# A change to a kernel

A Trainium2 kernel in raw Bass. Each change is traced through the code before it is run; then its result is given, and at the end why.

## The inputs

From the reference program:

~~~python
D_MODEL = 2048
BATCH = 1
SEQ = 256
DEPTH = 1
MEM_LEN = 256
RWKV_HEADS = 16
RWKV_HEAD_DIM = 64
RWKV_WIDTH = RWKV_HEADS * RWKV_HEAD_DIM
ATT_Q_HEADS = 16
ATT_KV_HEADS = 4
ATT_HEAD_DIM = 64
ATT_WIDTH = ATT_Q_HEADS * ATT_HEAD_DIM
ATT_KV_WIDTH = ATT_KV_HEADS * ATT_HEAD_DIM
MIX_WIDTH = RWKV_WIDTH + ATT_WIDTH
WINDOW = 128
BLOCK = 128
DECAY_RANK = 96
ICLR_RANK = 96
VRES_RANK = 64
GATE_RANK = 256
GN_EPS = 64e-5
RWKV_COLS = 3 * RWKV_WIDTH + 2 * DECAY_RANK + 2 * ICLR_RANK + GATE_RANK
IN_COLS = RWKV_COLS + ATT_WIDTH + 2 * ATT_KV_WIDTH
N_BUCKETS = 32
MAX_DISTANCE = 128
XATT_HEADS = 4
XATT_HEAD_DIM = 128
XATT_WIDTH = XATT_HEADS * XATT_HEAD_DIM
N_GROUPS = 4
EXPERTS_PER_GROUP = 8
TOP_K = 2
D_EXPERT = 512
EPS = 1e-6
NEG_INF = -1e30
kernel_name = "hymba_rwkv7_swa_hmoe_encoder"
~~~

The reference program's inputs, by name, type and shape:

~~~text
x: float32 [1, 256, 2048]
mem: float32 [1, 256, 2048]
w_in: float32 [1, 2048, 5248]
shift_prev: float32 [1, 3712]
shift_next: float32 [1, 3712]
decay_w0: float32 [1, 2, 1024]
decay_w2: float32 [1, 2, 96, 1024]
iclr_a0: float32 [1, 2, 1024]
iclr_a2: float32 [1, 2, 96, 1024]
gate_w2: float32 [1, 256, 1024]
vres_v0: float32 [0, 1024]
vres_w1: float32 [0, 1024, 64]
vres_w2: float32 [0, 64, 1024]
k_k: float32 [1, 1024]
k_a: float32 [1, 1024]
r_k: float32 [1, 1024]
ln_x_gain: float32 [1, 1024]
ln_x_bias: float32 [1, 1024]
att_sink: float32 [1, 16]
att_out_gain: float32 [1, 1024]
rel_bias_table: float32 [32, 16]
w_out: float32 [1, 2048, 2048]
norm_mix: float32 [1, 2048]
norm_xatt: float32 [1, 2048]
mem_norm: float32 [1, 2048]
xatt_wq: float32 [1, 2048, 512]
xatt_wk: float32 [1, 2048, 512]
xatt_wv: float32 [1, 2048, 512]
xatt_wo: float32 [1, 512, 2048]
norm_moe: float32 [1, 2048]
router_coarse_w: float32 [1, 2048, 4]
router_coarse_b: float32 [1, 4]
router_fine_w: float32 [1, 2048, 32]
router_fine_b: float32 [1, 4, 8]
expert_w_gate: float32 [1, 4, 8, 2048, 512]
expert_w_up: float32 [1, 4, 8, 2048, 512]
expert_w_down: float32 [1, 4, 8, 512, 2048]
final_norm: float32 [2048]
~~~

## The kernel

This version passes the check below. Parts that the changes do not touch are left out, as marked.

~~~python
import math
from contextlib import ExitStack
import numpy as np
import concourse.bass as bass
from concourse import mybir
F32 = mybir.dt.float32
I32 = mybir.dt.int32
ALU = mybir.AluOpType
ACT = mybir.ActivationFunctionType
AX = mybir.AxisListType
ds = bass.ds
P = 128
D, T, TB = 2048, 256, 2
KD = D // P
C = 1024
CT = C // P
DR = 96
CH = 64
NCH = T // CH
AH = 16
BAND = 3 * P
XH, XD = 4, 128
NE, NG, EPG, F = 32, 4, 8, 512
NR = NG + NE
EPS, GN_EPS = 1e-6, 64e-5
# ... lines 26 to 28 left out
SLOT = KD * F
ID, BO, MK, SU, ON, IO, SM, TV, DI, HB = 0, 128, 256, 768, 896, 1024, 1088, 1344, 1348, 1356
NCST = 1357
P_MIX, P_XATT, P_MEM, P_SP, P_SN = 0, 16, 32, 64, 94
P_W0, P_A0, P_KK, P_KA, P_RK, P_LG, P_LB, P_AG = (128 + n for n in (0, 16, 32, 40, 48, 56, 64, 72))
def constants():
# ... lines 35 to 53 left out
    bucket = np.where(r > 0, 16, 0) + np.where(n < 8, n, np.minimum(large, 15))
    onehot = (bucket[None, :] == np.arange(32)[:, None]).astype(np.float32)
    band = np.where(n <= P, 0.0, -1e30).astype(np.float32)[None, :].repeat(AH, 0)
    return {"cst": c, "bucket": onehot, "band": np.ascontiguousarray(band)}
class Chain:
# ... lines 59 to 65 left out
    def link(self, ins):
        self.add(ins)
        self.sync()
    def enter(self, i, per):
        self.before = self.base + self.n
        self.base, self.n = self.before + i * per, 0
# ... lines 72 to 75 left out
    def leave(self, per, times):
        assert self.n == per, (self.n, per)
        self.base, self.n = self.before + per * times, 0
def encoder(nc, a, out):
    with ExitStack() as ctx:
# ... lines 81 to 84 left out
        ring = sb("ring", [P, 3, SLOT])
        hnT = sb("hnT", [P, KD, T])
        tokA = sb("tokA", [P, TB, D])
        rkv = sb("rkv", [P, 24, T])
        sw = sb("sw", [P, 2, CT, T])
        aa = sb("aa", [P, 2, CT, T])
        gg = sb("gg", [P, CT, T])
        tmp = sb("tmp", [P, 2064])
        cst = sb("cst_sb", [P, NCST])
        prm = sb("prm", [P, 208])
        dprm = sb("dprm", [P, 40])
        st = sb("st", [P, 64])
        exps = sb("exps", [P, 32])
        ps = ctx.enter_context(nc.psum_tensor("ps", [P, 8, 512], F32))
        ident = cst[:, ID:ID + P]
        tokB = sw[:].rearrange("p z c t -> p z (c t)")
        ringf = ring[:].rearrange("p s n -> p (s n)")
        tokAf = tokA[:].rearrange("p b d -> p (b d)")
        rkvf = rkv[:].rearrange("p c t -> p (c t)")
        def slot_k(s, n=F):
            return ring[:, s, 0:KD * n].rearrange("p (k n) -> p k n", n=n)
# ... lines 106 to 110 left out
        lact = tmp[:, 0:1536].rearrange("p (i t) -> p i t", t=T)
        raw = tmp[:, 1536:2052].rearrange("p (i t) -> p i t", t=T + 2)
        qT = tokAf[:, 0:2048].rearrange("p (i t) -> p i t", t=T)
        kx = tokAf[:, 2048:3072].rearrange("p (g e t) -> p g e t", g=2, e=2)
# ... lines 115 to 150 stand in the diff
        (KKR, SQ, CS0, CS1, Q0, Q1, QA, E_R0, E_B0, E_A0, E_R1, E_B1, E_A1, KD0, KD1, BON) = range(16)
        memtok = aa[:].rearrange("p z c t -> p z (c t)")
        memT = rkv[:, 0:16, :]
        kxT = rkv[:, 16:20, :]
# ... lines 155 to 170 left out
        rows_of = tmp[:, 1600:1600 + NE].bitcast(I32)
        sidx = sb("sidx", [P, 1], I32)
        nblk = sb("nblk", [P, 1], I32)
        wrel = nc.dram_tensor("wrel", (AH, 512), F32)
        y_dram = nc.dram_tensor("y_dram", (4 * T, D // 2), F32)
# ... lines 176 to 198 stand in the diff
        ya_tr ya_ev rw_zero rw_sq rw_n2 rw_bonus_in rw_bon rw_q rw_exp rw_prep rw_n2e rw_y0e rw_gram rw_mask rw_vp rw_x0
        rw_x0ev rw_xm rw_xa rw_pt rw_pte rw_tr rw_pne rw_rh rw_tt rw_tte rw_y0 rw_s rw_se rw_ys rw_yp
        rw_mu rw_dsq rw_var rw_out op_mm op_add xk_mm xk_ev xs_mm xs_max xs_exp xs_p xs_tr xs_trev xo_mm xo_ev
        xw_mm xw_add r_mm r_m r_pos r_posok r_oh r_ohv r_tab r_tabok r_cnt r_cntv
        m_gate m_sil m_up m_hg m_tr m_xe m_htr m_hT m_dn m_ya m_yv fin_h fin_sq fin_o sidx_ok rows_out pool_step""".split()
        S = {n: sem(n) for n in names}
        block = ctx.enter_context(nc.Block())
        def rows(eng, part, done="par_in"):
# ... lines 207 to 216 left out
            for i, r, src in todo[part::3]:
                eng.dma_start(praw[r:r + src.shape[0], i, 0:src.shape[1]], src).then_inc(S[done], 16)
        @block.sync
        def _(sp):
            xv = a["x"].rearrange("(b p) d -> p b d", p=P)
            sp.dma_start(tokA[:], xv).then_inc(S["x_in"], 16)
            for n in range(19):
                s = where[n]
                src, w = stream[n]
                dst = slot_d(s) if w == D else slot_k(s, w)
                if uses[n] > 1:
                    sp.wait_ge(used[s], uses[n] - 1)
                if n == 1:
                    rows(sp, 1)
                if n == 2:
# ... lines 232 to 238 stand in the diff
                        for e in range(2):
                            sp.dma_start(d[:, :, e], v[:, :, e]).then_inc(landed[s], 16)
                else:
                    sp.dma_start(dst, src).then_inc(landed[s], 16)
            def weights(s, name, e):
                if s == S_DOWN:
                    dst = slot_d(s).rearrange("p (h c) n -> p h (c n)", h=2)
                    src = a[name][ds(e, 1)].rearrange("o (h p c) n -> p (o h) (c n)", h=2, p=P)
                else:
                    dst = ring[:, s, :]
                    src = a[name][ds(e, 1)].rearrange("o (p k) n -> p (o k n)", p=P)
                sp.dma_start(dst, src).then_inc(landed[s], 16)
# ... lines 251 to 278 left out
        def _(pool):
            pool.memset(praw[:, :, :], 0.0).then_inc(S["praw_zero"], 1)
            pool.memset(raw[:, :, 0:1], 0.0)
            pool.memset(raw[:, :, T + 1:T + 2], 0.0).then_inc(S["raw_zero"], 1)
            pool.memset(exps[:, 0:8], 0.0)
# ... lines 284 to 302 stand in the diff
            pool.wait_ge(S["hn_tr"], 16)
            for dst, g in ((gain_moe, "norm_moe"), (gain_fin, "final_norm")):
                pool.dma_start(dst, bass.AP(tensor=a[g].tensor, offset=0, ap=[[0, P], [1, D]])).then_inc(S["gain_in"], 16)
            pool.wait_ge(S["xs_tr"], 4)
            pool.dma_start(wr[:, :, 0:NG], a["wc"].rearrange("(p k) n -> p k n", p=P)).then_inc(S["route_in"], 16)
            pool.dma_start(wr[:, :, NG:NR], a["wf"].rearrange("(p k) n -> p k n", p=P)).then_inc(S["route_in"], 16)
            pool.dma_start(rb[:, 0:NG], bass.AP(tensor=a["bc"].tensor, offset=0, ap=[[0, P], [1, NG]])).then_inc(S["route_in"], 16)
            pool.dma_start(rb[:, NG:NR], bass.AP(tensor=a["bf"].tensor, offset=0, ap=[[0, P], [1, NE]])).then_inc(S["route_in"], 16)
            for n in ("sidx_ok", "rows_out"):
                pool.sem_inc(S[n], 1)
            def scatter(e, j):
                pool.tensor_copy(sidx[:], rows_of[:, ds(e, 1)]).then_inc(S["sidx_ok"], 1)
# ... lines 315 to 324 left out
            with pool.Fori(0, blocks) as b:
                pool.wait_ge(S["r_cnt"], b + 1)
                pool.sem_inc(S["pool_step"], 1)
                with pool.Fori(0, NE) as e:
# ... lines 329 to 335 stand in the diff
        def _(act):
            ac = Chain(act, S["act_chain"])
            A = nc.scalar.activation
            act.dma_start(cst[:], a["cst"]).then_inc(S["cst_in"], 16)
            rows(act, 0)
            act.dma_start(dw2, a["decay_w2"].rearrange("z r c -> r z c")).then_inc(S["lora_in"], 16)
            act.dma_start(aw2, a["iclr_a2"].rearrange("z r c -> r z c")).then_inc(S["lora_in"], 16)
            act.dma_start(gw2, a["gate_w2"].rearrange("(k p) c -> p k c", p=P)).then_inc(S["lora_in"], 16)
            def squares(n, ready, value):
                src, junk = NORMS[n][0], NORMS[n][1]
                act.wait_ge(ready, value)
                for b in range(TB):
                    A(junk[:, b, :], src[:, b, :], ACT.Square, accum_out=stat(n, 0)[:, b:b + 1]).then_inc(S["sq_done"], 1)
            def std(n, turn_):
                act.wait_ge(S["var_done"], turn_)
                A(stat(n, 2), stat(n, 1), ACT.Sqrt).then_inc(S["std_done"], 1)
            def turned(n):
                dst, g = NORMS[n][3], NORMS[n][4]
                for k in range(2, KD, 4):
                    act.wait_ge(S["hn_tr"], KD // 2 * n + k // 2 + 1)
                    for c in (k, k + 1):
                        src = ps[:, k // 2, T * (c % 2):T * (c % 2) + T]
                        if g is None:
                            ins = A(dst[:, c, :], src, ACT.Copy)
                        else:
                            ins = A(dst[:, c, :], src, ACT.Copy, scale=prm[:, g + c:g + c + 1])
                    ins.then_inc(S["hn_ev_a"], 1)
            squares(0, S["x_in"], 16)
# ... lines 364 to 420 stand in the diff
                    act.wait_ge(S["rw_q"], p + 1)
                    A(ew[:, E_R0], ew[:, Q0], ACT.Exp, scale=-C0)
                    A(ew[:, E_B0], ew[:, Q0], ACT.Exp, scale=C0)
                    A(ew[:, E_A0], ew[:, QA], ACT.Exp, scale=-C0)
                    A(gam[:, 0:3], exps[:, 16:19], ACT.Exp, scale=-C0).then_inc(S["rw_exp"], 1)
                else:
                    A(ew[:, E_R1], ew[:, Q1], ACT.Exp, scale=-C0)
                    A(ew[:, E_B1], ew[:, Q1], ACT.Exp, scale=C0)
                    A(ew[:, E_A1], ew[:, CS1], ACT.Exp, scale=C0)
                    A(gam[:, 5:8], exps[:, 28:31], ACT.Exp, scale=-C0).then_inc(S["rw_exp"], 1)
            def key_norm(p):
                act.wait_ge(S["rw_n2e"], p + 1)
                A(ew[:, SQ], ew[:, SQ], ACT.Sqrt).then_inc(S["rw_nrm"], 1)
# ... lines 434 to 454 stand in the diff
                for g in range(4):
                    act.wait_ge(S["rw_x0"], 4 * p + g + 1)
                    even, odd = ps[:, 2 * g, :], ps[:, 2 * g + 1, :]
                    A(X[:, g, 0].rearrange("p e n -> p (e n)"), even[:, 0:P], ACT.Copy)
                    A(X[:, g, 1].rearrange("p e n -> p (e n)"), odd[:, 0:P], ACT.Copy)
# ... lines 460 to 464 left out
                for l in range(5):
                    for g in range(4):
                        act.wait_ge(S["rw_pt"], 20 * p + 4 * l + g + 1)
                        A(PT[:, g].rearrange("p e n -> p (e n)"), ps[:, 2 * g + 1, 0:T], ACT.Copy).then_inc(S["rw_pte"], 1)
# ... lines 469 to 506 left out
            for h in range(XH):
                act.wait_ge(S["xs_max"], h + 1)
                for b in range(TB):
                    k = 2 * h + b
                    A(xp[:, h, b, :], ps[:, 4 + h, T * b:T * b + T], ACT.Exp, bias=exps[:, 8 + k:9 + k], scale=XD ** -0.5,
                      accum_out=exps[:, 16 + k:17 + k]).then_inc(S["xs_exp"], 1)
# ... lines 513 to 565 left out
        def _(dve):
# ... lines 567 to 569 left out
            def rstd(n, width, eps, turn_):
                V.tensor_scalar(stat(n, 1), stat(n, 0), 1.0 / width, eps, ALU.mult, ALU.add).then_inc(S["var_done"], 1)
                dve.wait_ge(S["std_done"], turn_)
                dc.link(V.reciprocal(stat(n, 2), stat(n, 2)))
            def normed(n):
                src, _, dst, _, _ = NORMS[n]
# ... lines 576 to 588 left out
            def normed_moe(b):
# ... lines 590 to 594 left out
                V.scalar_tensor_tensor(by_tile, tokA[:, b, :].rearrange("p (q k) -> p q k", k=KD), stat(3, 2)[:, b:b + 1],
                                       gain_moe.rearrange("p (q k) -> p q k", k=KD), ALU.mult, ALU.mult).then_inc(S["fin_h"], 1)
            def turned(n):
                dst, g = NORMS[n][3], NORMS[n][4]
                for k in range(0, KD, 4):
                    dve.wait_ge(S["hn_tr"], KD // 2 * n + k // 2 + 1)
                    for c in (k, k + 1):
                        src = ps[:, k // 2, T * (c % 2):T * (c % 2) + T]
# ... lines 603 to 609 left out
            V.tensor_copy(prm[:, 0:208], ps[:, 7, 0:208]).then_inc(S["prm_ok"], 1)
            dve.wait_ge(S["prm_ok"], 1)
            turned(0)
# ... lines 613 to 666 stand in the diff
            dve.wait_ge(S["ya_done"], 16)
            for b in range(TB):
                y4 = ya[:, b, :].rearrange("p (h n) -> p h n", n=64)
                V.tensor_tensor(y4, y4, den[:, b, :].unsqueeze(2).broadcast_to([P, AH, 64]), ALU.mult).then_inc(S["ya_done"], 1)
# ... lines 671 to 679 left out
            def keys(p):
                dc.link(V.tensor_scalar(ew[:, KKR], tile_of(rkv, p + 8), of(P_KK, p), None, ALU.mult))
                V.tensor_tensor(ew[:, SQ], ew[:, KKR], ew[:, KKR], ALU.mult).then_inc(S["rw_sq"], 1)
# ... lines 683 to 710 left out
                V.scalar_tensor_tensor(ew[:, BON], ew[:, BON], of(P_RK, p), tile_of(rkv, p), ALU.mult, ALU.mult).then_inc(S["rw_bonus_in"], 1)
            def square_sums(src):
                V.tensor_scalar(ew[:, SQ], src, 1e-24, None, ALU.max).then_inc(S["rw_n2e"], 1)
            def bonus(p, src):
                dc.add(V.tensor_tensor(ew[:, BON], src, tile_of(rkv, p + 16), ALU.mult))
# ... lines 716 to 758 left out
            def pair_(p, first, last):
# ... lines 760 to 815 left out
                for g in range(4):
# ... lines 817 to 821 left out
                    V.scalar_tensor_tensor(TT[:, g, 0, :], ident, gam_now[:, 4 * z + c:4 * z + c + 1], ps[:, 2 * g + 1, 0:P], ALU.mult, ALU.add).then_inc(S["rw_tte"], 1)
# ... lines 823 to 827 left out
                if not last:
                    products_bk(p + 1, 1)
                    products_out(1)
                dc.sync()
                dve.wait_ge(S["rw_y0e"], p + 1)
# ... lines 833 to 864 stand in the diff
                dc.enter(i, PER)
                pair_(i + 1, False, False)
                dc.leave(PER, CT - 2)
            pair_(CT - 1, False, True)
# ... lines 869 to 876 left out
            dve.wait_ge(S["x2_in"], 16)
# ... lines 878 to 1015 left out
        def _(pe):
            mm = nc.tensor.matmul
            tr = nc.tensor.transpose
            pe.wait_ge(S["cst_in"], 16)
            pe.wait_ge(S["par_in"], 16 * 12)
            pe.wait_ge(S["par_in_pool"], 16 * 5)
# ... lines 1022 to 1024 left out
            def turn(n):
                src = NORMS[n][2]
# ... lines 1027 to 1032 left out
            def landing(n):
                pe.wait_ge(landed[where[n]], arrived[n])
            pe.wait_ge(S["prm_ok"], 1)
            pe.wait_ge(S["hn_done"], 1)
# ... lines 1037 to 1047 stand in the diff
                return lambda *x: n if x[0] == 0 else view[:, x[1], o:o + n]
# ... lines 1049 to 1066 stand in the diff
                q = slice(P * c, P * c + P)
                for z in range(2):
                    mm(ps[:, b0, T * z:T * z + T], dw2[:, z, q], lact[0:DR, z, :], start=True, stop=True)
                    mm(ps[:, b1, T * z:T * z + T], aw2[:, z, q], lact[0:DR, 2 + z, :], start=True, stop=True)
# ... lines 1071 to 1120 stand in the diff
                    pe.wait_ge(S["pt_ev"], i - 1)
# ... lines 1122 to 1128 stand in the diff
                pe.wait_ge(S["pt_ev"], i + 1)
                if i >= 2:
# ... lines 1131 to 1162 stand in the diff
                        pe.wait_ge(S["rw_yp"], p)
                    for i, keys_ in enumerate((BT, KT)):
                        for e in range(2):
                            q = slice(CH * e, CH * e + CH)
                            ins = mm(ps[:, 2 * g + e, T * i:T * i + T], keys_[q, z, P * b:P * b + P], AR[q, z, :, P * b:P * b + P],
# ... lines 1168 to 1260 left out
            for n in range(8):
# ... lines 1262 to 1264 left out
                for k in order:
# ... lines 1266 to 1270 left out
                    lhs = (gg[:, k, P * b:P * b + P] if k < CT else yaT[:, k - CT, P * b:P * b + P])
# ... lines 1272 to 1359 left out
            def half(x, k):
# ... lines 1361 to 1433 left out
~~~

## The check

Each version is built for the chip and then run in the instruction-level simulator with its race detector on. The run must end, and the outputs must be finite and agree with the reference within bounds. A version can fail by a data race, a semaphore race, a deadlock, NaN or inf, wrong values, a read of memory that it has not written, or a refusal by the build. The simulator fills memory that was never written with NaN and refuses most reads of bytes that still belong to an earlier tile.

## Change 1, to the kernel above

~~~diff
--- before.py
+++ after.py
@@ -115,36 +115,38 @@
         vtok = tokAf[:, 3072:3584].rearrange("p (b n) -> p b n", b=2)
         sht = tokAf[:, 3584:4096].rearrange("p (i t) -> p i t", t=T)
         praw = ring[:, 2, 0:256].rearrange("p (i n) -> p i n", i=2)
-        bias = ring[:, 2, 0:AH * BAND].rearrange("p (h j) -> p h j", h=AH)
-        prob = tmp[:, 0:1024].rearrange("p (i e j) -> p i e j", i=2, e=2)
-        probT = tmp[:, 1024:2048].rearrange("p (i e b q) -> p i e b q", i=2, e=2, b=2)
+        late = ring[:, 2, :]
+        bias = late[:, 0:4 * BAND].rearrange("p (i e j) -> p i e j", i=2, e=2)
+        prob = late[:, 1536:2560].rearrange("p (i e j) -> p i e j", i=2, e=2)
+        probT = late[:, 2560:3584].rearrange("p (i e b q) -> p i e b q", i=2, e=2, b=2)
         yaT = hnT[:, CT:KD, :]
         Vtok = hnT[:, 0:CT, :].rearrange("p c t -> p (c t)").rearrange("p (b n) -> p b n", b=2)
-        relw = ring[0:AH, 2, 6144:6656]
-        bucket = ring[0:32, 2, 6656:7168]
-        relT = ring[0:32, 2, 7168:7184]
-        band = ring[0:AH, 2, 7184:7696]
-        ya = ring[:, 1, 4096:6144].rearrange("p (b c) -> p b c", b=2)
-        yajunk = ring[:, 1, 6144:8192].rearrange("p (b c) -> p b c", b=2)
-        negm = ring[:, 2, 7696:7728].rearrange("p (b h) -> p b h", b=2)
-        den = ring[:, 2, 7728:7760].rearrange("p (b h) -> p b h", b=2)
-        skt = ring[:, 2, 7760:7792].rearrange("p (b h) -> p b h", b=2)
-        sinkb = tmp[:, 2048:2064]
-        W = ringf[:, SLOT:3 * SLOT]
-        AR = W[:, 0:1024].rearrange("p (z m t) -> p z m t", z=2, m=2)
-        BT = W[:, 2048:2560].rearrange("p (z t) -> p z t", z=2)
-        KT = W[:, 2560:3072].rearrange("p (z t) -> p z t", z=2)
-        BKh = W[:, 3072:4096].rearrange("p (m z t) -> p m z t", m=2, z=2)
-        GG = W[:, 4096:8192].rearrange("p (g e i m t) -> p g e i m t", g=4, e=2, i=2, m=2)
+        relw = late[0:AH, 3584:4096]
+        bucket = late[0:32, 4096:4608]
+        band = late[0:AH, 4608:5120]
+        relT = late[0:32, 5120:5136]
+        negm = late[:, 5136:5168].rearrange("p (b h) -> p b h", b=2)
+        den = late[:, 5168:5200].rearrange("p (b h) -> p b h", b=2)
+        skt = late[:, 5200:5232].rearrange("p (b h) -> p b h", b=2)
+        sinkb = late[:, 5232:5248]
+        yajunk = late[:, 0:2048].rearrange("p (b c) -> p b c", b=2)
+        ya = late[:, 5632:7680].rearrange("p (b c) -> p b c", b=2)
+        sht_late = late[:, 7680:8192].rearrange("p (i t) -> p i t", t=T)
+        early = ring[:, 1, :]
+        GG = early[:, 0:4096].rearrange("p (g e i m t) -> p g e i m t", g=4, e=2, i=2, m=2)
         GB, GK = GG[:, :, :, 0], GG[:, :, :, 1]
-        X = W[:, 8192:9216].rearrange("p (g m e n) -> p g m e n", g=4, m=2, e=2)
-        PT = W[:, 9216:10240].rearrange("p (g e n) -> p g e n", g=4, e=2)
-        PN = W[:, 10240:11264].rearrange("p (g e n) -> p g e n", g=4, e=2)
-        BKx = W[:, 11264:13312].rearrange("p (g c m n) -> p g c m n", g=4, c=2, m=2)
-        RH = W[:, 13312:13824].rearrange("p (g t) -> p g t", g=4)
-        TT = W[:, 13824:14848].rearrange("p (g c n) -> p g c n", g=4, c=2)
-        SS = W[:, 14848:15360].rearrange("p (z i n) -> p z i n", z=2, i=2)
-        Vp = W[:, 15360:15616].rearrange("p (b n) -> p b n", b=2)
+        X = early[:, 4096:5120].rearrange("p (g m e n) -> p g m e n", g=4, m=2, e=2)
+        PT = early[:, 5120:6144].rearrange("p (g e n) -> p g e n", g=4, e=2)
+        PN = early[:, 6144:7168].rearrange("p (g e n) -> p g e n", g=4, e=2)
+        TT = early[:, 7168:8192].rearrange("p (g c n) -> p g c n", g=4, c=2)
+        AR = late[:, 0:1024].rearrange("p (z m t) -> p z m t", z=2, m=2)
+        BT = late[:, 1024:1536].rearrange("p (z t) -> p z t", z=2)
+        KT = late[:, 1536:2048].rearrange("p (z t) -> p z t", z=2)
+        BKh = late[:, 2048:3072].rearrange("p (m z t) -> p m z t", m=2, z=2)
+        BKx = late[:, 3072:5120].rearrange("p (g c m n) -> p g c m n", g=4, c=2, m=2)
+        SS = late[:, 5120:5632].rearrange("p (z i n) -> p z i n", z=2, i=2)
+        Vp = late[:, 5632:5888].rearrange("p (b n) -> p b n", b=2)
+        RH = late[:, 7680:8192].rearrange("p (g t) -> p g t", g=4)
         nrm_ = tmp[:, 0:5 * T].rearrange("p (i t) -> p i t", t=T)
         Yp, DEV, VAR, DSQ, BNS = (nrm_[:, i] for i in range(5))
         ew = tokAf[:, 0:4096].rearrange("p (i t) -> p i t", t=T)
@@ -176,23 +178,24 @@
         w_in = a["w_in"].rearrange("(k p) n -> p k n", p=P)
         w_out = a["w_out"].rearrange("(k p) n -> p k n", p=P)
         RC = 3 * C
-        stream = [(w_in[:, :, RC:RC + 384], 384), (w_in[:, :, RC + 384:RC + 640], 256)]
+        RA = RC + 640
+        stream = [(w_in[:, :, RC:RC + 384], 384), (w_in[:, :, RC + 384:RC + 640], 256), (w_in[:, :, RA + C:RA + C + F], F)]
+        stream += [(w_in[:, :, RA + F * n:RA + F * n + F], F) for n in range(2)]
         stream += [(w_in[:, :, F * n:F * n + F], F) for n in range(6)]
-        stream += [(w_in[:, :, RC + 640 + F * n:RC + 640 + F * n + F], F) for n in range(3)]
         stream += [(w_out[:, :, F * n:F * n + F], F) for n in range(4)]
         stream += [(a[n].rearrange("(k p) n -> p k n", p=P), F) for n in ("xatt_wk", "xatt_wv", "xatt_wq")]
         stream += [(a["xatt_wo"].rearrange("(k p) n -> p k n", p=P), D)]
-        where = [n % 3 for n in range(11)] + [(n + 1) % 3 for n in range(11, 19)]
+        where = [0, 1, 2] + [(n + 1) % 2 for n in range(3, 11)] + [(n + 1) % 3 for n in range(11, 19)]
         uses = [where[:n + 1].count(where[n]) for n in range(19)]
         static = [where.count(s) for s in range(3)]
-        pieces = [8 if n in (8, 9) else 1 for n in range(19)]
+        pieces = [8 if n in (3, 4) else 1 for n in range(19)]
         arrived = [16 * sum(pieces[m] for m in range(n + 1) if where[m] == where[n]) for n in range(19)]
         begun = [max(arrived[n] for n in range(19) if where[n] == s) for s in range(3)]
         S_GATE, S_UP, S_DOWN = 2, 0, 1
         L_OUT, L_K, L_V, L_Q, L_O = 11, 15, 16, 17, 18
         landed = [sem(f"landed{s}") for s in range(3)]
         used = [sem(f"used{s}") for s in range(3)]
-        names = """x_in cst_in par_in par_in_pool lora_in rel_in sink_in wrel_out bias_in x2_in mem_in gain_in route_in
+        names = """x_in cst_in par_in par_in_pool lora_in rel_in sink_in wrel_out bias_in0 bias_in1 x2_in mem_in gain_in route_in
         scattered y_in0 y_in1 out_done praw_zero prm_tr prm_ok dve_chain dve_chain2 act_chain
         sq_done var_done std_done rw_nrm rw_vare rw_std hn_done hn_tr hn_ev_a hn_ev_v raw_zero kx_zero tile_mm tile_ev tile_sh lora_act
         lora_mm lora_ev v_tr v_ev rel_mm rel_ok sc_mm sc_sum sc_max pr_done pt_tr pt_ev o_mm ya_done ya_sq ya_hn
@@ -232,7 +235,7 @@
                     sp.wait_ge(S["prm_tr"], 1)
                 if n == 12:
                     sp.wait_ge(S["rw_yp"], CT)
-                if n in (8, 9):
+                if n in (3, 4):
                     for j in range(4):
                         d = dst[:, :, P * j:P * j + P].rearrange("p k (e n) -> p k e n", e=2)
                         v = src.rearrange("p k (e j n) -> p k e j n", e=2, j=4)[:, :, :, j, :]
@@ -284,19 +287,21 @@
             rows(pool, 2, "par_in_pool")
             pool.wait_ge(S["hn_done"], 1)
             pool.memset(tokAf[:, 2048:3072], 0.0).then_inc(S["kx_zero"], 1)
-            pool.wait_ge(used[2], 3)
+            pool.wait_ge(used[2], 1)
             for dst, src in ((bucket, a["bucket"]), (relT, a["rel_bias_table"]), (band, a["band"])):
                 pool.dma_start(dst, src).then_inc(S["rel_in"], 16)
-            pool.wait_ge(S["tile_sh"], 30)
             pool.dma_start(sinkb, bass.AP(tensor=a["att_sink"].tensor, offset=0, ap=[[0, P], [1, AH]])).then_inc(S["sink_in"], 16)
             pool.wait_ge(S["rel_ok"], 1)
             pool.dma_start(wrel.ap(), relw).then_inc(S["wrel_out"], 16)
             pool.wait_ge(S["wrel_out"], 16)
-            toep = bass.AP(tensor=wrel, offset=0, ap=[[1, P], [512, AH], [1, BAND]])
-            pool.dma_start(bias, toep).then_inc(S["bias_in"], 16)
-            pool.wait_ge(S["sc_sum"], 16)
-            pool.memset(W[:, 11264:13312], 0.0)
-            pool.memset(W[:, 14848:15360], 0.0).then_inc(S["rw_zero"], 1)
+            for jq in range(8):
+                if jq >= 2:
+                    pool.wait_ge(S["sc_sum"], 2 * jq - 2)
+                toep = bass.AP(tensor=wrel, offset=512 * (8 * (jq // 4) + jq % 4), ap=[[1, P], [4 * 512, 2], [1, BAND]])
+                pool.dma_start(bias[:, jq % 2], toep).then_inc(S[f"bias_in{jq % 2}"], 16)
+            pool.wait_ge(S["ya_done"], 18)
+            pool.wait_ge(S["ya_sq"], 3)
+            pool.memset(late[:, 3072:5632], 0.0).then_inc(S["rw_zero"], 1)
             pool.wait_ge(S["rw_xa"], 24 * (CT - 1) + 24)
             pool.dma_start(tokA[:], a["x"].rearrange("(b p) d -> p b d", p=P)).then_inc(S["x2_in"], 16)
             pool.dma_start(memtok, a["mem"].rearrange("(b p) d -> p b d", p=P)).then_inc(S["mem_in"], 16)
@@ -329,7 +334,7 @@
                     scatter(e, b * NE + e)
         def stat(n, k):
             return st[:, n * 6 + 2 * k:n * 6 + 2 * k + 2]
-        LORA_BANKS = ((4, 5, 6), (7, 0, 1))
+        LORA_BANKS = ((2, 3, 4), (5, 6, 7))
         NORMS = [(tokA, tokB, tokB, hnT, P_MIX), (memtok, tokB, memtok, memT, P_MEM),
                  (tokA, tokB, tokB, hnT, P_XATT), (tokA, tokB, tokB, hnT, None)]
         @block.scalar
@@ -364,57 +369,51 @@
             std(0, 1)
             act.wait_ge(S["prm_ok"], 1)
             turned(0)
-            def tile_raw(m, t, rows_):
+            def tile_raw(m, n, rows_):
                 act.wait_ge(S["tile_mm"], m + 1)
-                if t >= 2:
-                    act.wait_ge(S["tile_sh"], m - 1)
-                A(raw[0:rows_, t % 2, 1:T + 1], ps[0:rows_, t % 4, 0:T], ACT.Copy).then_inc(S["tile_ev"], 1)
+                if n >= 2:
+                    act.wait_ge(S["tile_sh"], n - 1)
+                A(raw[0:rows_, n % 2, 1:T + 1], ps[0:rows_, m % 2, 0:T], ACT.Copy).then_inc(S["tile_ev"], 1)
+            def lora_out(c):
+                act.wait_ge(S["lora_mm"], c + 1)
+                b0, b1, b2 = LORA_BANKS[c % 2]
+                for z in range(2):
+                    A(sw[:, z, c, :], ps[:, b0, T * z:T * z + T], ACT.Sigmoid, bias=prm[:, P_W0 + 8 * z + c:P_W0 + 8 * z + c + 1])
+                    A(aa[:, z, c, :], ps[:, b1, T * z:T * z + T], ACT.Sigmoid, bias=prm[:, P_A0 + 8 * z + c:P_A0 + 8 * z + c + 1])
+                A(gg[:, c, :], ps[:, b2, 0:T], ACT.Copy).then_inc(S["lora_ev"], 1)
             act.wait_ge(S["raw_zero"], 1)
             for m in range(6):
                 tile_raw(m, m, DR if m < 4 else P)
             act.wait_ge(S["tile_sh"], 6)
             A(lact[0:DR, 0:2, :], lact[0:DR, 0:2, :], ACT.Tanh).then_inc(S["lora_act"], 1)
             A(lact[:, 4:6, :], lact[:, 4:6, :], ACT.Sigmoid).then_inc(S["lora_act"], 1)
-            for c in range(CT):
-                act.wait_ge(S["lora_mm"], c + 1)
-                b0, b1, b2 = LORA_BANKS[c % 2]
-                for z in range(2):
-                    A(sw[:, z, c, :], ps[:, b0, T * z:T * z + T], ACT.Sigmoid, bias=prm[:, P_W0 + 8 * z + c:P_W0 + 8 * z + c + 1])
-                    A(aa[:, z, c, :], ps[:, b1, T * z:T * z + T], ACT.Sigmoid, bias=prm[:, P_A0 + 8 * z + c:P_A0 + 8 * z + c + 1])
-                A(gg[:, c, :], ps[:, b2, 0:T], ACT.Copy).then_inc(S["lora_ev"], 1)
-            with act.Fori(0, 2) as i:
-                for t in range(12):
-                    tile_raw(6 + 12 * i + t, 2 + t, P)
             act.wait_ge(S["kx_zero"], 1)
-            for m in range(30, 42):
+            for m in range(6, 18):
                 act.wait_ge(S["tile_mm"], m + 1)
-                src = ps[:, m % 4, 0:T]
-                if m < 38:
-                    A(qT[:, m - 30, :], src, ACT.Copy).then_inc(S["tile_ev"], 1)
-                elif m < 40:
-                    A(kx[0:64, m - 38, 0, :], src[0:64], ACT.Copy)
-                    A(kx[64:128, m - 38, 1, :], src[64:128], ACT.Copy).then_inc(S["tile_ev"], 1)
+                src = ps[:, m % 2, 0:T]
+                if m < 8:
+                    A(kx[0:64, m - 6, 0, :], src[0:64], ACT.Copy)
+                    A(kx[64:128, m - 6, 1, :], src[64:128], ACT.Copy).then_inc(S["tile_ev"], 1)
+                elif m < 10:
+                    A(vtok[:, m - 8, :], src, ACT.Copy).then_inc(S["tile_ev"], 1)
                 else:
-                    A(vtok[:, m - 40, :], src, ACT.Copy).then_inc(S["tile_ev"], 1)
-            for n in range(4):
-                act.wait_ge(S["v_tr"], n + 1)
-                A(Vtok[:, n // 2, F * (n % 2):F * (n % 2) + F], ps[:, n, :], ACT.Copy).then_inc(S["v_ev"], 1)
+                    A(qT[:, m - 10, :], src, ACT.Copy).then_inc(S["tile_ev"], 1)
+                if m > 10:
+                    lora_out(m - 11)
+            lora_out(CT - 1)
             def pt_out(i):
                 act.wait_ge(S["pt_tr"], i + 1)
                 if i >= 2:
                     act.wait_ge(S["o_mm"], i - 1)
-                A(probT[:, i % 2].rearrange("p e b q -> p (e b q)"), ps[:, 2 + i % 2, :], ACT.Copy).then_inc(S["pt_ev"], 1)
-            for i in range(17):
-                if i < 16:
-                    jq, qb = i // 2, i % 2
-                    act.wait_ge(S["sc_max"], i + 1)
-                    for e in range(2):
-                        h = 8 * (jq // 4) + jq % 4 + 4 * e
-                        ins = A(prob[:, i % 2, e, :], prob[:, i % 2, e, :], ACT.Exp, bias=negm[:, qb, h:h + 1],
-                                accum_out=den[:, qb, h:h + 1])
-                    ins.then_inc(S["pr_done"], 1)
-                if i >= 1:
-                    pt_out(i - 1)
+                A(probT[:, i % 2].rearrange("p e b q -> p (e b q)"), ps[:, 6 + i % 2, :], ACT.Copy).then_inc(S["pt_ev"], 1)
+            def exp_scores(i):
+                jq, qb = i // 2, i % 2
+                act.wait_ge(S["sc_max"], i + 1)
+                for e in range(2):
+                    h = 8 * (jq // 4) + jq % 4 + 4 * e
+                    ins = A(prob[:, i % 2, e, :], prob[:, i % 2, e, :], ACT.Exp, bias=negm[:, qb, h:h + 1],
+                            accum_out=den[:, qb, h:h + 1])
+                ins.then_inc(S["pr_done"], 1)
             gam = exps[:, 0:8]
             def exponentials(p, half):
                 if half == 0:
@@ -434,21 +433,34 @@
             def head_std(p):
                 act.wait_ge(S["rw_vare"], p + 1)
                 A(VAR, VAR, ACT.Sqrt).then_inc(S["rw_std"], 1)
-            act.wait_ge(S["sc_sum"], 17)
-            A(skt, skt, ACT.Exp).then_inc(S["ya_sq"], 1)
-            act.wait_ge(S["ya_done"], 18)
-            for b in range(TB):
-                A(yajunk[:, b, :], ya[:, b, :], ACT.Square, accum_out=stat(4, 0)[:, b:b + 1]).then_inc(S["ya_sq"], 1)
-            std(4, 2)
-            key_norm(0)
-            for half in range(2):
-                exponentials(0, half)
+            for j in range(24):
+                tile_raw(18 + j, 6 + j, P)
+                if 1 <= j <= 16:
+                    pt_out(j - 1)
+                if j < 16:
+                    exp_scores(j)
+                if j == 17:
+                    act.wait_ge(S["sc_sum"], 17)
+                    A(skt, skt, ACT.Exp).then_inc(S["ya_sq"], 1)
+                if j == 18:
+                    act.wait_ge(S["ya_done"], 18)
+                    for b in range(TB):
+                        A(yajunk[:, b, :], ya[:, b, :], ACT.Square, accum_out=stat(4, 0)[:, b:b + 1]).then_inc(S["ya_sq"], 1)
+                if j == 20:
+                    for half in range(2):
+                        exponentials(0, half)
+                    std(4, 2)
+                if j == 21:
+                    key_norm(0)
             for c in range(CT):
-                act.wait_ge(S["ya_tr"], c + 1)
-                A(yaT[:, c, :], ps[:, c, 0:T], ACT.Copy, scale=prm[:, P_AG + c:P_AG + c + 1]).then_inc(S["ya_ev"], 1)
-            act.wait_ge(S["rw_zero"], 1)
+                act.wait_ge(S["ya_tr"], c // 2 * 2 + 2)
+                A(yaT[:, c, :], ps[:, 2 + c // 2, T * (c % 2):T * (c % 2) + T], ACT.Copy,
+                  scale=prm[:, P_AG + c:P_AG + c + 1]).then_inc(S["ya_ev"], 1)
             def pair_(p, first, last):
                 act.wait_ge(S["rw_gram"], 4 * p + 1)
+                if first:
+                    act.wait_ge(S["rw_zero"], 1)
+                    act.wait_ge(S["v_ev"], 4)
                 for b in range(TB):
                     ins = A(Vp[:, b, :], Vtok[:, b, ds(P * p, P)], ACT.Copy)
                 ins.then_inc(S["rw_vp"], 1)
@@ -613,54 +625,55 @@
             dc.link(V.tensor_tensor(dprm[:, 0:30], prm[:, P_SP:P_SP + 30], prm[:, P_SN:P_SN + 30], ALU.add))
             dc.link(V.tensor_scalar(dprm[:, 0:30], dprm[:, 0:30], -1.0, 1.0, ALU.mult, ALU.add))
             dc.link(V.tensor_scalar(dprm[:, 30:38], prm[:, P_KA:P_KA + 8], -1.0, 1.0, ALU.mult, ALU.add))
-            def shift(m, t, dst, col, rows_):
+            def shift(m, n, dst, col, rows_, scratch):
                 dve.wait_ge(S["tile_ev"], m + 1)
-                r, o = raw[0:rows_, t % 2], sht[0:rows_, t % 2]
-                dc.link(V.tensor_scalar(o, r[:, 1:T + 1], dprm[0:rows_, col(0)], None, ALU.mult))
-                dc.link(V.scalar_tensor_tensor(o, r[:, 0:T], prm[0:rows_, col(P_SP)], o, ALU.mult, ALU.add))
-                V.scalar_tensor_tensor(dst, r[:, 2:T + 2], prm[0:rows_, col(P_SN)], o, ALU.mult, ALU.add).then_inc(S["tile_sh"], 1)
+                r, o = raw[0:rows_, n % 2], scratch[0:rows_, n % 2]
+                dc.link(V.tensor_scalar(o, r[:, 1:T + 1], dprm[0:rows_, col:col + 1], None, ALU.mult))
+                dc.link(V.scalar_tensor_tensor(o, r[:, 0:T], prm[0:rows_, P_SP + col:P_SP + col + 1], o, ALU.mult, ALU.add))
+                V.scalar_tensor_tensor(dst, r[:, 2:T + 2], prm[0:rows_, P_SN + col:P_SN + col + 1], o, ALU.mult, ALU.add).then_inc(S["tile_sh"], 1)
             dve.wait_ge(S["hn_done"], 1)
             for m in range(6):
                 rows_ = DR if m < 4 else P
-                shift(m, m, lact[0:rows_, m, :], lambda o: slice(o + 24 + m, o + 25 + m), rows_)
-            dve.wait_ge(S["lora_ev"], CT)
-            with dve.Fori(0, 2) as i:
-                dc.enter(i, 24)
-                for t in range(12):
-                    shift(6 + 12 * i + t, 2 + t, rkv[:, ds(12 * i + t, 1), :].rearrange("p o t -> p (o t)"),
-                          lambda o: ds(12 * i + (t + o), 1), P)
-                dc.leave(24, 2)
+                shift(m, m, lact[0:rows_, m, :], 24 + m, rows_, sht)
             dve.wait_ge(S["rel_mm"], 1)
-            V.tensor_tensor(relw, ps[0:AH, 4, :], band, ALU.add).then_inc(S["rel_ok"], 1)
-            dve.wait_ge(S["bias_in"], 16)
-            dve.wait_ge(S["sink_in"], 16)
+            V.tensor_tensor(relw, ps[0:AH, 2, :], band, ALU.add).then_inc(S["rel_ok"], 1)
             def o_out(i):
                 jq, qb = i // 2, i % 2
                 h = 8 * (jq // 4) + jq % 4
                 dve.wait_ge(S["o_mm"], i + 1)
                 dst = ya[:, qb, :].rearrange("p (h n) -> p h n", n=64)[:, h:h + 5:4, :]
-                V.tensor_copy(dst, ps[:, 4 + i % 2, 0:P].rearrange("p (e n) -> p e n", e=2)).then_inc(S["ya_done"], 1)
-            for i in range(18):
-                if i < 16:
-                    jq, qb = i // 2, i % 2
-                    h = 8 * (jq // 4) + jq % 4
-                    hs = slice(h, h + 5, 4)
-                    dve.wait_ge(S["sc_mm"], i + 1)
-                    if i >= 2:
-                        dve.wait_ge(S["pt_tr"], i - 1)
-                    pr = prob[:, i % 2]
-                    last = BAND - 1 - (P if qb == 0 else 0)
-                    keys = slice(last, last - T if last >= T else None, -1)
-                    V.scalar_tensor_tensor(pr, ps[:, i % 2, :].rearrange("p (e j) -> p e j", e=2), 0.125,
-                                           bias[:, hs, keys], ALU.mult, ALU.add).then_inc(S["sc_sum"], 1)
-                    dve.wait_ge(S["sc_sum"], i + 1)
-                    dc.link(V.tensor_reduce(negm[:, qb, hs], pr, AX.X, ALU.max))
-                    dc.link(V.tensor_tensor(negm[:, qb, hs], negm[:, qb, hs], sinkb[:, hs], ALU.max))
-                    V.tensor_scalar(negm[:, qb, hs], negm[:, qb, hs], -1.0, None, ALU.mult).then_inc(S["sc_max"], 1)
+                V.tensor_copy(dst, ps[:, 2 + i % 2, 0:P].rearrange("p (e n) -> p e n", e=2)).then_inc(S["ya_done"], 1)
+            def biased(i):
+                jq, qb = i // 2, i % 2
+                h = 8 * (jq // 4) + jq % 4
+                hs = slice(h, h + 5, 4)
+                if qb == 0:
+                    dve.wait_ge(S[f"bias_in{jq % 2}"], 16 * (jq // 2 + 1))
+                dve.wait_ge(S["sc_mm"], i + 1)
                 if i >= 2:
-                    o_out(i - 2)
+                    dve.wait_ge(S["pt_tr"], i - 1)
+                pr = prob[:, i % 2]
+                last = BAND - 1 - (P if qb == 0 else 0)
+                keys = slice(last, last - T if last >= T else None, -1)
+                V.scalar_tensor_tensor(pr, ps[:, 4 + i % 2, :].rearrange("p (e j) -> p e j", e=2), 0.125,
+                                       bias[:, jq % 2, :, keys], ALU.mult, ALU.add).then_inc(S["sc_sum"], 1)
+                dve.wait_ge(S["sc_sum"], i + 1)
+                dc.link(V.tensor_reduce(negm[:, qb, hs], pr, AX.X, ALU.max))
+                dc.link(V.tensor_tensor(negm[:, qb, hs], negm[:, qb, hs], sinkb[:, hs], ALU.max))
+                V.tensor_scalar(negm[:, qb, hs], negm[:, qb, hs], -1.0, None, ALU.mult).then_inc(S["sc_max"], 1)
+            def projected(j):
+                shift(18 + j, 6 + j, rkv[:, j, :], j, P, sht if j < 17 else sht_late)
+            dve.wait_ge(S["lora_ev"], CT)
+            dve.wait_ge(S["sink_in"], 16)
+            for j in range(18):
+                projected(j)
+                if j >= 2:
+                    o_out(j - 2)
+                if j < 16:
+                    biased(j)
             dve.wait_ge(S["sc_max"], 16)
             V.tensor_tensor(skt, negm, sinkb.unsqueeze(1).broadcast_to([P, 2, AH]), ALU.add).then_inc(S["sc_sum"], 1)
+            projected(18)
             dve.wait_ge(S["ya_sq"], 1)
             dc.link(V.tensor_tensor(den, den, skt, ALU.add))
             dc.link(V.reciprocal(den, den))
@@ -833,32 +846,39 @@
                 dve.wait_ge(S["rw_ys"], 6 * p + 6)
                 dc.link(V.tensor_tensor(Yp[:, CH:T], Yp[:, CH:T], ps[:, 5, T + CH:2 * T], ALU.add))
                 V.tensor_tensor(Yp[:, 0:T - CH], Yp[:, 0:T - CH], ps[:, 7, T:2 * T - CH], ALU.add).then_inc(S["rw_yp"], 1)
+            projected(19)
             keys(0)
             for z in range(2):
                 sums(0, z)
             middles()
             about()
             before(0)
+            projected(20)
+            dve.wait_ge(S["ya_sq"], 3)
+            rstd(4, C, EPS, 2)
+            for b in range(TB):
+                V.tensor_scalar(ya[:, b, :], ya[:, b, :], stat(4, 2)[:, b:b + 1], None, ALU.mult).then_inc(S["ya_hn"], 1)
+            projected(21)
             dve.wait_ge(S["rw_n2"], 1)
             square_sums(ps[:, 7, 0:T])
-            dve.wait_ge(S["ya_sq"], 3)
-            rstd(4, C, EPS, 2)
-            for b in range(TB):
-                V.tensor_scalar(ya[:, b, :], ya[:, b, :], stat(4, 2)[:, b:b + 1], None, ALU.mult).then_inc(S["ya_hn"], 1)
             for part in range(2):
                 scaled_keys(0, part)
             bonus_terms(0)
+            projected(22)
             key_norms(0)
             unit_keys()
-            dve.wait_ge(S["rw_zero"], 1)
             for z in range(2):
                 products_ar(0, z)
                 products_bk(0, z)
                 products_out(z, signal=False)
             dve.wait_ge(S["rw_bon"], 1)
-            bonus(0, ps[:, 0, 0:T])
+            bonus(0, ps[:, 7, 0:T])
             dc.sync()
             dve.sem_inc(S["rw_prep"], 1)
+            projected(23)
+            for n in range(4):
+                dve.wait_ge(S["v_tr"], n + 1)
+                V.tensor_copy(Vtok[:, n % 2, F * (n // 2):F * (n // 2) + F], ps[:, 6 + n % 2, :]).then_inc(S["v_ev"], 1)
             pair_(0, True, False)
             PER = 44
             with dve.Fori(0, CT - 2) as i:
@@ -1037,11 +1057,13 @@
             turn(0)
             pe.wait_ge(S["hn_ev_a"], 4)
             pe.wait_ge(S["hn_ev_v"], 4)
-            def tile(t, w):
+            def tile(m, w):
                 rows_ = w(0)
+                if m >= 2:
+                    pe.wait_ge(S["tile_ev"], m - 1)
                 for k in range(KD):
                     lhs = w(1, k)
-                    ins = mm(ps[0:rows_, t % 4, 0:T], lhs, hnT[:, k, :], start=k == 0, stop=k == KD - 1)
+                    ins = mm(ps[0:rows_, m % 2, 0:T], lhs, hnT[:, k, :], start=k == 0, stop=k == KD - 1)
                 ins.then_inc(S["tile_mm"], 1)
             def cols(s, w, o, n):
                 view = slot_k(s, w)
@@ -1049,18 +1071,11 @@
             def leave(s, m):
                 pe.wait_ge(S["tile_mm"], m)
                 pe.sem_inc(used[s], 1)
-            landing(0)
-            for m in range(4):
-                tile(m, cols(0, 384, DR * m, DR))
-            leave(0, 4)
-            landing(1)
-            for m in range(4, 6):
-                pe.wait_ge(S["tile_ev"], m - 3)
-                tile(m, cols(1, 256, P * (m - 4), P))
-            leave(1, 6)
-            pe.wait_ge(S["lora_in"], 48)
-            pe.wait_ge(S["lora_act"], 2)
-            for c in range(CT):
+            def lora_up(c):
+                if c == 0:
+                    pe.wait_ge(S["lora_in"], 48)
+                    pe.wait_ge(S["lora_act"], 2)
+                    pe.wait_ge(S["rel_ok"], 1)
                 if c >= 2:
                     pe.wait_ge(S["lora_ev"], c - 1)
                 b0, b1, b2 = LORA_BANKS[c % 2]
@@ -1071,50 +1086,41 @@
                 for k in range(2):
                     ins = mm(ps[:, b2, 0:T], gw2[:, k, q], lact[:, 4 + k, :], start=k == 0, stop=k == 1)
                 ins.then_inc(S["lora_mm"], 1)
-            pe.wait_ge(S["lora_ev"], CT)
-            with pe.Fori(0, 2) as i:
-                for t in range(12):
-                    s = (2 + t // 4) % 3
-                    if t % 4 == 0:
-                        pe.wait_ge(landed[s], 16 * (i + uses[2 + t // 4]))
-                    pe.wait_ge(S["tile_ev"], 12 * i + t + 3)
-                    tile(2 + t, cols(s, F, P * (t % 4), P))
-                    if t % 4 == 3:
-                        leave(s, 12 * i + t + 7)
-            for m in range(30, 42):
-                n = 8 + (m - 30) // 4
-                s = where[n]
-                if (m - 30) % 4 == 0:
+            landing(0)
+            for m in range(4):
+                tile(m, cols(0, 384, DR * m, DR))
+            leave(0, 4)
+            landing(1)
+            for m in range(4, 6):
+                tile(m, cols(1, 256, P * (m - 4), P))
+            leave(1, 6)
+            landing(2)
+            for m in range(6, 8):
+                tile(m, cols(2, F, P * (m - 6), P))
+            for b in range(TB):
+                pe.wait_ge(S["tile_ev"], 7 + b)
+                for k in range(KD):
+                    ins = mm(ps[:, b, 0:T], hnT[:, k, P * b:P * b + P], slot_k(2)[:, k, T:2 * T], start=k == 0, stop=k == KD - 1)
+                ins.then_inc(S["tile_mm"], 1)
+            leave(2, 10)
+            for i in range(CT):
+                n = 3 + i // 4
+                if i % 4 == 0:
                     landing(n)
-                pe.wait_ge(S["tile_ev"], m - 3)
-                if m == 38:
+                tile(10 + i, cols(where[n], F, P * (i % 4), P))
+                if i % 4 == 3:
+                    leave(where[n], 11 + i)
+                if i == 0:
                     pe.wait_ge(S["rel_in"], 48)
-                    mm(ps[0:AH, 4, :], relT, bucket, start=True, stop=True).then_inc(S["rel_mm"], 1)
-                if m < 38:
-                    tile(m, cols(s, F, P * ((m - 30) % 4), P))
-                elif m < 40:
-                    tile(m, cols(s, F, P * (m - 38), P))
+                    mm(ps[0:AH, 2, :], relT, bucket, start=True, stop=True).then_inc(S["rel_mm"], 1)
                 else:
-                    b = m - 40
-                    for k in range(KD):
-                        ins = mm(ps[:, m % 4, 0:T], hnT[:, k, P * b:P * b + P], slot_k(s)[:, k, T:2 * T], start=k == 0, stop=k == KD - 1)
-                    ins.then_inc(S["tile_mm"], 1)
-                if (m - 30) % 4 == 3:
-                    leave(s, m + 1)
-            pe.wait_ge(S["tile_sh"], 30)
-            pe.wait_ge(S["tile_ev"], 42)
-            for n in range(4):
-                b = n // 2
-                for c in range(4):
-                    ins = tr(ps[:, n, P * c:P * c + P], rkv[:, 16 + 4 * (n % 2) + c, P * b:P * b + P], ident)
-                ins.then_inc(S["v_tr"], 1)
-            pe.wait_ge(S["v_ev"], 4)
-            pe.wait_ge(S["rel_ok"], 1)
+                    lora_up(i - 1)
+            lora_up(CT - 1)
             def scores(i):
                 jq, qb = i // 2, i % 2
                 if i >= 2:
                     pe.wait_ge(S["sc_sum"], i - 1)
-                mm(ps[:, i % 2, :], qT[:, jq, P * qb:P * qb + P], kx[:, jq // 4].rearrange("p e t -> p (e t)"), start=True, stop=True).then_inc(S["sc_mm"], 1)
+                mm(ps[:, 4 + i % 2, :], qT[:, jq, P * qb:P * qb + P], kx[:, jq // 4].rearrange("p e t -> p (e t)"), start=True, stop=True).then_inc(S["sc_mm"], 1)
             def turn_p(i):
                 pe.wait_ge(S["pr_done"], i + 1)
                 if i >= 2:
@@ -1122,7 +1128,7 @@
                 for e in range(2):
                     for b in range(TB):
                         o = P * (2 * e + b)
-                        ins = tr(ps[:, 2 + i % 2, o:o + P], prob[:, i % 2, e, P * b:P * b + P], ident)
+                        ins = tr(ps[:, 6 + i % 2, o:o + P], prob[:, i % 2, e, P * b:P * b + P], ident)
                 ins.then_inc(S["pt_tr"], 1)
             def values(i):
                 G = i // 8
@@ -1131,32 +1137,60 @@
                     pe.wait_ge(S["ya_done"], i - 1)
                 for e in range(2):
                     for b in range(TB):
-                        ins = mm(ps[:, 4 + i % 2, 64 * e:64 * e + 64], probT[:, i % 2, e, b, :],
+                        ins = mm(ps[:, 2 + i % 2, 64 * e:64 * e + 64], probT[:, i % 2, e, b, :],
                                  vtok[:, b, 64 * (2 * G + e):64 * (2 * G + e) + 64], start=b == 0, stop=b == 1)
                 ins.then_inc(S["o_mm"], 1)
-            for i in range(18):
-                if i < 16:
-                    scores(i)
-                if 1 <= i <= 16:
-                    turn_p(i - 1)
-                if i >= 2:
-                    values(i - 2)
             ones2 = cst[:, BO:BO + P]
-            pe.wait_ge(S["rw_sq"], 1)
-            mm(ps[:, 7, 0:T], ones2, ew[:, SQ], start=True, stop=True).then_inc(S["rw_n2"], 1)
+            for j in range(24):
+                n = 5 + j // 4
+                if j % 4 == 0:
+                    landing(n)
+                tile(18 + j, cols(where[n], F, P * (j % 4), P))
+                if j % 4 == 3:
+                    leave(where[n], 19 + j)
+                if j == 0:
+                    pe.wait_ge(S["lora_ev"], CT)
+                if 2 <= j <= 17:
+                    values(j - 2)
+                if 1 <= j <= 16:
+                    turn_p(j - 1)
+                if j < 16:
+                    scores(j)
+                if j == 20:
+                    pe.wait_ge(S["rw_sq"], 1)
+                    mm(ps[:, 7, 0:T], ones2, ew[:, SQ], start=True, stop=True).then_inc(S["rw_n2"], 1)
+                if j == 22:
+                    pe.wait_ge(S["rw_bonus_in"], 1)
+                    mm(ps[:, 7, 0:T], ones2, ew[:, BON], start=True, stop=True).then_inc(S["rw_bon"], 1)
+            pe.wait_ge(S["ya_done"], 18)
             pe.wait_ge(S["ya_hn"], 2)
             for c in range(CT):
                 for b in range(TB):
-                    ins = tr(ps[:, c, P * b:P * b + P], ya[:, b, P * c:P * c + P], ident)
+                    o = T * (c % 2) + P * b
+                    ins = tr(ps[:, 2 + c // 2, o:o + P], ya[:, b, P * c:P * c + P], ident)
                 ins.then_inc(S["ya_tr"], 1)
-            pe.wait_ge(S["rw_zero"], 1)
-            pe.wait_ge(S["rw_bonus_in"], 1)
-            pe.wait_ge(S["ya_ev"], 8)
-            mm(ps[:, 0, 0:T], ones2, ew[:, BON], start=True, stop=True).then_inc(S["rw_bon"], 1)
+            def v_turn(n):
+                b = n % 2
+                if n < 2:
+                    pe.wait_ge(S["rw_prep"], 1)
+                else:
+                    pe.wait_ge(S["v_ev"], n - 1)
+                    pe.wait_ge(S["tile_sh"], 30)
+                for c in range(4):
+                    ins = tr(ps[:, 6 + b, P * c:P * c + P], rkv[:, 16 + 4 * (n // 2) + c, P * b:P * b + P], ident)
+                ins.then_inc(S["v_tr"], 1)
+            for n in range(4):
+                v_turn(n)
             def pair_(p, first, last):
                 pe.wait_ge(S["rw_prep"], p + 1)
                 for g in range(4):
                     z, b = g // 2, g % 2
+                    if g == 0 and first:
+                        pe.wait_ge(S["tile_ev"], 42)
+                    if g in (1, 2) and first:
+                        pe.wait_ge(S["ya_ev"], 4 * g)
+                    if g == 3 and first:
+                        pe.wait_ge(S["v_ev"], 4)
                     if g == 0 and not first:
                         pe.wait_ge(S["rw_y0e"], p)
                     if g == 2 and not first:
~~~

### Trace

1. The hunks in order:
- Views: `bias`, `prob`, `probT`, `relw`, `bucket`, `band`, `ya`, `AR`, `BKx`, `SS`, `Vp`, `RH` move to slot 2 (`late`); `GG`, `X`, `PT`, `PN`, `TT` to slot 1 (`early`). `W` goes.
- Stream: key/value weights become stream 2, query 3 and 4, rkv 5 to 10; `where`, `pieces` follow.
- Semaphores: `bias_in` splits in two.
- SP: the eight-piece load moves to n 3, 4.
- Pool: per-pair Toeplitz loads, a later memset.
- `LORA_BANKS`: banks 2 to 7.
- ACT, DVE, PE: attention is interleaved with the 24 rkv tiles; LoRA with the query tiles; V transposes follow, evicted by DVE.
- PE `pair_`: first-time bank waits.

2. Ring order. `where` is 0,1,2, then 0,1,0,1,0,1,0,1, then 0,1,2,0,1,2,0,1. Slot 0 holds streams 0,3,5,7,9,11, so n=11 waits `used[0]` at 5, after five leaves. Slot 2 holds 2,13,16: does n=13, needing only `used[2]` at 1, land on live `late` data? SP is sequential and has waited `rw_yp` at `CT` for n=12. That wait also protects `early`. For n=3, 4 the arrival rises by 128, matching 4*2 pieces of 16. Closed.

3. Bytes of `late`, in fp32 columns: bias 0:1536, prob 1536:2560, probT 2560:3584, relw to 4096, bucket to 4608, band to 5120, relT to 5136, negm, den, skt to 5232, sinkb to 5248, ya 5632:7680, `sht_late` 7680:8192. All disjoint. First writers come after `used[2]` reaches 1, which follows `leave(2, 10)`; relw comes after `rel_mm`, which needs the `rel_in` loads.

4. Second life of `late`. The memset of 3072:5632 covers probT's tail, relw, bucket, band, relT, negm, den, skt and sinkb. It waits `ya_done` 18 and `ya_sq` 3, so values (`o_mm` behind `ya_done` 16), den's use and skt are finished; the relw DMA was awaited by `wrel_out`. `yajunk` 0:2048 is written after `ya_done` 18, when bias and prob are dead. AR, BT, KT and BKh follow DVE's `ya_sq` 3 wait. Vp 5632:5888 overlays ya: ACT writes it after `rw_gram`, and PE issues the ya transposes before that. The Trainium skill states that matmuls start and complete in program order, so ya is read by then. RH overlays `sht_late`, last used by `projected(23)`, before DVE's `pair_(0)`; PE also waits `tile_sh` 30.

5. Does removing the `rw_zero` waits on PE and DVE expose BKx or SS? The printed products go to AR, BT, KT, BKh by view name, though their bodies are left out. ACT waits `rw_zero` before raising `rw_vp`, and state products need Vp. The BKx evictions and SS uses are left out; nothing printed shows an unordered one.

6. Bias slots. For jq=2 Pool waits `sc_sum` 2, i.e. iterations 0 and 1, the readers of slot 0. For jq=7 it waits 12, covering iterations 10 and 11 (jq=5). DVE waits 16*(jq//2+1) on that slot's own semaphore: jq=7 waits 64. The heads are h and h+4, matching step 4*512. The farthest element is 512*15+127+383=8190, inside 8192.

7. Tile banks. `tile(m)` uses bank m%2 and waits `tile_ev` m-1, the eviction of m-2; the V tiles wait 7 and 8 for m=8, 9. Raw slot: `tile_raw(18+j, 6+j)` waits `tile_sh` 5+j, the shift of n-2. At j=23 that is 28, `projected(21)`. Query rows: m=10..17 go to `qT` 0..7.

8. LoRA. `lora_up(0)` writes bank 2 after `rel_ok`, so the bias product has been read. ACT runs `lora_out(m-11)` for m=11..17, then 7. PE at i=6, `lora_up(5)`, waits `lora_ev` 4, given at ACT's m=14, which needs only tile i=4. No cycle. PE waits `lora_ev` CT at j=0 before scores touch bank 4; DVE has it before writing rkv.

9. Interleaved loop at j=5. PE: tile 23, `values(3)`, `turn_p(4)`, `scores(5)`. `values(3)` needs `pt_ev` 4 from ACT step 4; `turn_p(4)` needs `pr_done` 5, also step 4. ACT step 5: tile, `pt_out(4)` needing `pt_tr` 5 and `o_mm` 3, then exp needing `sc_max` 6. DVE: `projected(5)`, `o_out(3)` needing `o_mm` 4, `biased(5)` needing `sc_mm` 6 and `pt_tr` 4. Each need comes earlier in the chain. Trips 0 and 1 drop the delayed terms. Scores use banks 4,5; transposes 6,7; values 2,3; the reuse waits match parity two.

10. Does the tail deadlock? ACT at j=17 needs `sc_sum` 17, which DVE raises before `projected(18)`. At j=18 ACT evicts tile 36 first, letting DVE run `projected(18)` and raise `ya_done` 18. DVE: `projected(19)`, keys, `before(0)`; ACT at j=20 evicts tile 38, then exponentials on `rw_q`. `projected(20)` needs `tile_ev` 39, already given; `rstd` then feeds `std(4, 2)`. PE j=20 needs `rw_sq`, available; `rw_n2` lets DVE reach `square_sums` after `projected(21)`, and ACT's `key_norm` follows tile 39. PE j=22 needs `rw_bonus_in`, which DVE raises before `projected(22)`. Tile 41 follows and `projected(23)` comes after `rw_prep`. No cycle.

11. Overlay `ew` on qT, kx, vtok, sht. KKR and SQ are written after DVE waited `sc_mm` 16 and `o_mm` 16, so PE has finished with qT, kx, vtok. BON and KD1 (3584:4096) lie on `sht`; from j=17 scratch is `sht_late`. Closed. The old sinkb overlap with `raw` also disappears.

12. V turns. n=0,1 read rkv 16..19. Is `projected(19)` complete? Tile 41 waited `tile_ev` 40, and ACT's tile 39 waited `tile_sh` 26, which is exactly `projected(19)`. n=2,3 wait `tile_sh` 30. Banks 6, 7: bank 7's bonus read precedes `rw_prep`; n=2, 3 wait `v_ev` 1, 2. `Vtok` gets b=n%2, half n//2, matching the reads, and overwrites hnT only after all PE tiles.

13. First grams: g=0 banks 0,1 wait `tile_ev` 42; g=1 banks 2,3 wait `ya_ev` 4; g=2 banks 4,5 wait 8; g=3 waits `v_ev` 4. The ya transposes pack c and c+1 per bank; ACT waits for both before reading, so no PE write meets an ACT read in that bank, the collision the Trainium skill warns of.

14. The traced waits and overlays hold. The riskiest new access is the V transpose reading rkv 16..19 behind only `rw_prep`, closed through `tile_ev` and `tile_sh` 26. The remaining doubt is BKx and SS in left-out lines. The forecast is a pass.

Verdict before the run: it passes the check (chance of passing: 79 in 100).

### Result

The version passed the check. It also gave the right result on a Trainium2 chip.

## Why change 1 passed

A near version failed with a semaphore race:

~~~text
SemaphoreRace: DVE (I-1510) waits for semaphore $114 bias_in >= 16, which can be met by Pool (I-224) (incremented it to 16) and also by Pool (I-225) (incremented it to 32): on hardware the wait may pass after either.
~~~

From that version to this one:

~~~diff
--- before.py
+++ after.py
@@ -196,5 +196,5 @@
         landed = [sem(f"landed{s}") for s in range(3)]
         used = [sem(f"used{s}") for s in range(3)]
-        names = """x_in cst_in par_in par_in_pool lora_in rel_in sink_in wrel_out bias_in x2_in mem_in gain_in route_in
+        names = """x_in cst_in par_in par_in_pool lora_in rel_in sink_in wrel_out bias_in0 bias_in1 x2_in mem_in gain_in route_in
         scattered y_in0 y_in1 out_done praw_zero prm_tr prm_ok dve_chain dve_chain2 act_chain
         sq_done var_done std_done rw_nrm rw_vare rw_std hn_done hn_tr hn_ev_a hn_ev_v raw_zero kx_zero tile_mm tile_ev tile_sh lora_act
@@ -299,5 +299,5 @@
                     pool.wait_ge(S["sc_sum"], 2 * jq - 2)
                 toep = bass.AP(tensor=wrel, offset=512 * (8 * (jq // 4) + jq % 4), ap=[[1, P], [4 * 512, 2], [1, BAND]])
-                pool.dma_start(bias[:, jq % 2], toep).then_inc(S["bias_in"], 16)
+                pool.dma_start(bias[:, jq % 2], toep).then_inc(S[f"bias_in{jq % 2}"], 16)
             pool.wait_ge(S["ya_done"], 18)
             pool.wait_ge(S["ya_sq"], 3)
@@ -454,5 +454,5 @@
                     key_norm(0)
             for c in range(CT):
-                act.wait_ge(S["ya_tr"], c + 1)
+                act.wait_ge(S["ya_tr"], c // 2 * 2 + 2)
                 A(yaT[:, c, :], ps[:, 2 + c // 2, T * (c % 2):T * (c % 2) + T], ACT.Copy,
                   scale=prm[:, P_AG + c:P_AG + c + 1]).then_inc(S["ya_ev"], 1)
@@ -648,5 +648,6 @@
                 h = 8 * (jq // 4) + jq % 4
                 hs = slice(h, h + 5, 4)
-                dve.wait_ge(S["bias_in"], 16 * (jq + 1))
+                if qb == 0:
+                    dve.wait_ge(S[f"bias_in{jq % 2}"], 16 * (jq // 2 + 1))
                 dve.wait_ge(S["sc_mm"], i + 1)
                 if i >= 2:
~~~

The easiest place to break was the refill of two bias buffers by loads in flight together. Pool issues jq=0 and jq=1 with no wait between them, since only `if jq >= 2:` waits. In the near version both raised one `bias_in`, and DVE waited `16 * (jq + 1)`. The message shows it: DVE (I-1510) waits for 16, which Pool (I-224), likely jq=0, or Pool (I-225), likely jq=1, can meet.

The DMA skill page supports the hazard on trn2: two loads in flight on one semaphore can fill a count of 16 before the first has wholly landed. DVE could then add stale bias bytes.

The passing lines give each buffer its own count: `S[f"bias_in{jq % 2}"]`, waited at `16 * (jq // 2 + 1)`. The next load on that semaphore, jq+2, waits `sc_sum` 2*jq+2. DVE raises that with the bias add of jq's second iteration, so after its bias wait. For jq=0 that is 16 on `bias_in0`, and jq=2 is issued behind `sc_sum` 2. No wait can be met by a later increment.

The trace in hindsight. Step 6 decided it: it pairs each refill's `sc_sum` wait with the slot's own semaphore and gets 12 and 64 for jq=7, as the code does.

Step 8 is false: "which needs only tile i=4". `lora_out(3)` at m=14 also waits `lora_mm` 4, from `lora_up(3)`, which PE issues at i=4, still before i=6.

Step 2 is false in "Slot 0 holds streams 0,3,5,7,9,11": streams 14 and 17 are there too; the wait at 5 is right.

Step 1 is false in what moves to which slot: `bias`, `relw`, `bucket`, `band`, `BKx`, `SS`, `Vp` and `RH` already lay in slot 2, and `GG` in slot 1, so they stay within their slot.

Step 9 is loose in "Trips 0 and 1 drop the delayed terms": trip 1 already runs `turn_p(0)` and `pt_out(0)`, and lacks only `values` and `o_out`.

Step 5 (BKx, SS, the use of Vp) and step 10 (where `rw_q` rises) rested on left-out lines. The pass settles the doubt about BKx and SS.

To carry over. When a change splits one load into several issued ahead of their reader, check that a load which a wait does not count raises that wait's semaphore only after the wait or after the loads that it counts: give each buffer its own, and check that its next load is held until the reader has passed that wait.
